# A change to a kernel

A Trainium2 kernel in raw Bass. Each change is traced through the code before it is run; then its result is given, and at the end why.

## The inputs

From the reference program:

~~~python
D_MODEL = 2048
BATCH = 1
SEQ = 256
DEPTH = 1
DEC_BATCH = 1
DEC_SEQ = 32
PAST_LEN = 256
CHUNK = 64
Q_BLOCK = 128
ROPE_THETA = 500000.0
EPS = 1e-6
A_HEADS = 8
A_KV_HEADS = 2
A_HEAD_DIM = 128
A_ROT = A_HEAD_DIM // 4
A_WIDTH = A_HEADS * A_HEAD_DIM
IDX_HEADS = 16
IDX_DIM = 64
IDX_ROT = IDX_DIM // 4
TOPK_MAX = 256
B_HEADS = 8
Q_LORA = 512
KV_LORA = 512
NOPE_DIM = 128
ROPE_DIM = 64
V_DIM = 128
B_WIDTH = B_HEADS * V_DIM
SPLIT_SIZES = (A_WIDTH, A_KV_HEADS * A_HEAD_DIM, A_KV_HEADS * A_HEAD_DIM, A_WIDTH,
               IDX_HEADS * IDX_DIM, IDX_DIM, IDX_HEADS,
               Q_LORA, KV_LORA, ROPE_DIM, B_WIDTH, 2 * D_MODEL)
PROJ_WIDTH = sum(SPLIT_SIZES)
kernel_name = 'dsa_mla_gated_hybrid_stream_step'
_drawn_inputs = setup_inputs
def setup_inputs(seed: int = 0) -> dict:
    key = jax.random.key(seed)
    ks = jax.random.split(key, 20)
    f32 = jnp.float32
    nrm = lambda k, shape, s: jax.random.normal(k, shape, f32) * s
    return {
        'x_prompt': nrm(ks[0], (BATCH, SEQ, D_MODEL), 1.0),
        'x_sample': nrm(ks[1], (DEC_BATCH, DEC_SEQ, D_MODEL), 1.0),
        'cache_a_k': nrm(ks[2], (DEPTH, DEC_BATCH, PAST_LEN, A_KV_HEADS, A_HEAD_DIM), 1.0),
        'cache_a_v': nrm(ks[3], (DEPTH, DEC_BATCH, PAST_LEN, A_KV_HEADS, A_HEAD_DIM), 1.0),
        'cache_idx_k': nrm(ks[4], (DEPTH, DEC_BATCH, PAST_LEN, IDX_DIM), 1.0),
        'cache_mla_ckv': nrm(ks[5], (DEPTH, DEC_BATCH, PAST_LEN, KV_LORA), 1.0),
        'cache_mla_krope': nrm(ks[6], (DEPTH, DEC_BATCH, PAST_LEN, ROPE_DIM), 1.0),
        'norm_g': 1.0 + nrm(ks[7], (DEPTH, D_MODEL), 0.01),
        'w_in': nrm(ks[8], (DEPTH, D_MODEL, PROJ_WIDTH), D_MODEL ** -0.5),
        'w_uq': nrm(ks[9], (DEPTH, Q_LORA, B_HEADS, NOPE_DIM + ROPE_DIM), Q_LORA ** -0.5),
        'q_norm_g': 1.0 + nrm(ks[10], (DEPTH, Q_LORA), 0.01),
        'kv_norm_g': 1.0 + nrm(ks[11], (DEPTH, KV_LORA), 0.01),
        'w_uk': nrm(ks[12], (DEPTH, KV_LORA, B_HEADS, NOPE_DIM), KV_LORA ** -0.5),
        'w_uv': nrm(ks[13], (DEPTH, KV_LORA, B_HEADS, V_DIM), KV_LORA ** -0.5),
        'w_o_a': nrm(ks[14], (DEPTH, A_WIDTH, D_MODEL), A_WIDTH ** -0.5),
        'w_o_b': nrm(ks[15], (DEPTH, B_WIDTH, D_MODEL), B_WIDTH ** -0.5),
        'w_out': nrm(ks[16], (DEPTH, D_MODEL, D_MODEL), D_MODEL ** -0.5),
        'final_g': 1.0 + nrm(ks[17], (D_MODEL,), 0.01),
    }
def setup_inputs(seed=0):
    import zlib
    import numpy as np
    out = dict(_drawn_inputs(seed))
    spreads = {}
    factors = {'cache_mla_krope': 3.687,
     'norm_g': 5.558,
     'q_norm_g': 8.0,
     'kv_norm_g': 5.511,
     'final_g': 5.651}
    for name, (base, spread) in spreads.items():
        noise = np.random.default_rng([zlib.crc32(name.encode()), seed]).standard_normal(out[name].shape)
        drawn = base * np.exp(spread * noise) if base else spread * noise
        out[name] = __import__('jax').numpy.asarray(drawn.astype(out[name].dtype))
    for name, factor in factors.items():
        out[name] = (out[name] * factor).astype(out[name].dtype)
    return out
~~~

## The kernel

This version passes the check below. Parts that the changes do not touch are left out, as marked.

~~~python
from contextlib import ExitStack
import numpy as np
import concourse.bass as bass
from concourse import mybir
F32 = mybir.dt.float32
F32R = mybir.dt.float32r
ALU = mybir.AluOpType
ACT = mybir.ActivationFunctionType
AX_X = mybir.AxisListType.X
P = 128
D_MODEL = 2048
SEQ, DEC, PAST = 256, 32, 256
NTOK = DEC + SEQ
NKEY = PAST + NTOK
# ... lines 15 to 20 left out
B_HEADS, NOPE, ROPE = 8, 128, 64
LORA = 512
KD = D_MODEL // P
KL = LORA // P
KH = KD // 2
# ... lines 26 to 31 left out
COL_AQ, COL_AK, COL_AV, COL_AGATE, COL_IQ, COL_IK, COL_IW, COL_CQ, COL_CKV, COL_KR, COL_BGATE, COL_MG, PROJ = (
    0, 1024, 1280, 1536, 2560, 3584, 3648, 3664, 4176, 4688, 4752, 5776, 9872)
TOK = [(0, DEC), (DEC, P), (DEC + P, P)]
NEW = PAST
PROMPT = PAST + DEC
# ... lines 37 to 39 left out
RAW = 4
G_SMALL, G_IQ, G_AK, G_AV, G_CQ, G_AQ, G_FILL_A, G_FILL_B, G_MG, G_GATE, G_END = 0, 1, 5, 6, 7, 11, 15, 19, 23, 31, 39
STEP_AK = 2 * G_AK
# ... lines 43 to 62 stand in the diff
    return {G_FILL_A: 8, G_FILL_B: 0, G_MG: 16}[max(g for g in (G_FILL_A, G_FILL_B, G_MG) if g <= group)] \
        + 2 * (group - max(g for g in (G_FILL_A, G_FILL_B, G_MG) if g <= group))
class Tally:
    def __init__(self, sem):
        self.sem, self.n, self.it, self.per = sem, 0, None, 0
    def add(self, ins):
        ins.then_inc(self.sem, 1)
# ... lines 70 to 74 left out
        self.it, self.per, self.start = it, per, self.n
    def leave(self, turns):
        assert self.n - self.start == self.per, (self.n - self.start, self.per)
        self.n, self.it = self.start + self.per * turns, None
def attention_units():
    units = []
# ... lines 81 to 88 stand in the diff
def filling(turn, units, filled):
    left = FILLING - filled
    return range(filled + turn * left // (units + 1), filled + (turn + 1) * left // (units + 1)) if turn >= 0 else ()
UNITS = attention_units()
# ... lines 93 to 99 stand in the diff
IDX_UNITS = indexer_units()
IDX_PIECES = 12
# ... lines 102 to 112 left out
def hybrid_layer(nc, d):
    def rows(ap, k):
        return ap.rearrange("(k p) n -> p k n", p=P)
    w_in = rows(d["w_in"], KD)
    w_uq = d["w_uq"].rearrange("(k p) n -> p k n", p=P)
    w_uk = d["w_uk"].rearrange("(k p) n -> p k n", p=P)
    w_uv = d["w_uv"].rearrange("(k p) n -> p k n", p=P)
# ... lines 120 to 123 left out
    with ctx:
        def sem(name):
            return ctx.enter_context(nc.semaphore(name))
        def at(name, shape, offset, dtype=F32):
            t = nc.alloc_sbuf_tensor_at(name, shape, dtype, offset=offset)
            end = offset + 4 * int(np.prod(shape[1:]))
            assert end <= nc.sbuf_usable_end, (name, end)
            return t, end
        def row(start, *parts):
            made = []
            for name, shape, *dtype in parts:
                t, start = at(name, shape, start, *dtype)
                start = -(-start // 32) * 32
                made.append(t)
            return (*made, start)
        (norm_g, x_hi, x_lo, small_t, raw, w_hi, w_lo, ident, ones, rope_tab, lora_g, small_u, x_rstd, o_base) = row(
            -(-nc.sbuf_base // 64) * 64,
            ("norm_g_sb", [P, KD]), ("x_hi", [P, KD, NTOK], F32R), ("x_lo", [P, KD, NTOK], F32R), ("small_t", [P, 16]),
            ("raw", [P, RAW, 2048]),
            ("w_hi", [P, 2, 2048], F32R), ("w_lo", [P, 2, 2048], F32R), ("ident_sb", [P, P]), ("ones", [P, P]),
            ("rope_sb", [P, 6, NTOK]), ("lora_g", [P, 2, KL]), ("small_u", [P, 12]),
# ... lines 145 to 147 left out
        o_t, arena = at("o_t", [P, 16, NTOK], o_base)
        z_stage, z_shuf, z_cos, sq_z, lat_var, lat_r, _ = row(
            o_base, ("z_stage", [P, 2, 2, NTOK]), ("z_shuf", [P, 2, NTOK]), ("z_cos", [P, 2, NTOK]),
            ("sq_z", [P, KL, NTOK]), ("lat_var", [P, 2, NTOK]), ("lat_r", [P, 2, NTOK]))
        og_lo, _ = at("og_lo", [P, 16, NTOK], o_base, F32R)
# ... lines 153 to 159 stand in the diff
                                               ("x_root", [P, NTOK]))
        assert d_end <= at_y
        probs_a, probs_ta, aq_t, ka_t, va_past, kv_tok, work, at_l = row(
# ... lines 163 to 165 left out
        cq_hi, cq_lo, ckv_tok, iw_tok, top8, ik_tok, kr_tok, _ = row(
# ... lines 167 to 169 left out
        relu_ring, _ = at("relu_ring", [P, 4, 512], at_l)
        k_past, idx_past, kr_past, _ = row(
            at_l + 32 * NTOK, ("k_past", [P, 2, 256]), ("idx_past", [P, 2, 2 * IDX_DIM]), ("kr_past", [P, 2, 2 * ROPE]))
        iq_t, _ = at("iq_t", [P, 8, NTOK], at_f)
        lora_z, _ = at("lora_z", [P, 2, KL, NTOK], at_f)
        ik_t, ik_z, kr_swap, _ = row(at_x, ("ik_t", [P, NKEY]), ("ik_z", [P, NTOK]), ("kr_swap", [P, NTOK]))
# ... lines 176 to 187 stand in the diff
            ("gate_x", [P, 2, 2, NTOK]), ("y_a", [P, 2, NTOK]), ("y_b", [P, 2, NTOK]))
        m_hi, m_lo = x_hi, x_lo
        h_tok, _ = at("h_tok", [P, 3, D_MODEL], at_f - 32 * NTOK)
        final_g, h_stage, h_sum, h_sq, h_ss, _ = row(
            at_y + 64 * NTOK, ("final_g_sb", [P, D_MODEL]), ("h_stage", [P, 2, 2, NTOK]),
            ("h_sum", [P, 2, 3, 256]), ("h_sq", [P, 256]), ("h_ss", [P, 3, 8]))
        ps = ctx.enter_context(nc.psum_tensor("ps", [P, 8, 512], F32))
# ... lines 195 to 200 left out
        raw_landed = [sem(f"raw_landed{i}") for i in range(RAW)]
        hi_done, lo_done, step_done = sem("hi_done"), sem("lo_done"), sem("step_done")
# ... lines 203 to 208 left out
        ckv_past_landed, res_landed, fg_landed = sem("ckv_past_landed"), sem("res_landed"), sem("fg_landed")
        xsq_done, xss_done, xsum_ready, xvar_done, xroot_done = (
            sem(n) for n in ("xsq_done", "xss_done", "xsum_ready", "xvar_done", "xroot_done"))
        xhi_done, xlo_done = sem("xhi_done"), sem("xlo_done")
        small_copied, roped, tr_ready, tr_copied = (sem(n) for n in ("small_copied", "roped", "tr_ready", "tr_copied"))
        idx_ready, relu_done, idx_added = sem("idx_ready"), sem("relu_done"), sem("idx_added")
        sq_done, sumsq_ready, lat_var_done, lat_root_done, lat_normed = (
            sem(n) for n in ("sq_done", "sumsq_ready", "lat_var_done", "lat_root_done", "lat_normed"))
        lat_hi, lat_lo, past_lat_ready, past_lat_hi, past_lat_lo, tok_ready, tok_copied = (
            sem(n) for n in ("lat_hi", "lat_lo", "past_lat_ready", "past_lat_hi", "past_lat_lo", "tok_ready",
                             "tok_copied"))
        h_weighted, h_rstd, h_ready_act = sem("h_weighted"), sem("h_rstd"), sem("h_ready_act")
        ones_set, h_cleared, gate_mixed = sem("ones_set"), sem("h_cleared"), sem("gate_mixed")
        scores_ready, scores_read, neg_ready, p_ready, pn_ready = (
# ... lines 223 to 228 stand in the diff
        y_read, m_done, merge_done = sem("y_read"), sem("m_done"), sem("merge_done")
        hT_copied, ht_ready, h_added, h_squared, h_ready = (
            sem(n) for n in ("hT_copied", "ht_ready", "h_added", "h_squared", "h_ready"))
        h_var_done, h_root_done = sem("h_var_done"), sem("h_root_done")
        dve_self = sem("dve_self")
        kv_out, ckv_out, y_out = sem("kv_out"), sem("ckv_out"), sem("y_out")
        block = ctx.enter_context(nc.Block())
        def landed(step, it=0):
            return 16 * (step // RAW + 1) - (16 if step % RAW < 2 else 0) + 16 * it
        @block.sync
        def _(sp):
            for q in range(4):
                ks = slice(QUARTER * q, QUARTER * q + QUARTER)
                dst = raw[:, q // 2, 1024 * (q % 2):1024 * (q % 2) + 1024].rearrange("p (k n) -> p k n", k=QUARTER)
# ... lines 243 to 249 stand in the diff
            def load_w_in(group, turns, col):
                with sp.Fori(0, turns) as it:
                    for j in range(4):
                        load(steps_of(group) + j, w_in[:, KH * (j % 2):KH * (j % 2) + KH,
                                                       bass.ds(it * 512 + (col + 256 * (j // 2)), 256)], it)
            for j in range(8):
                col = COL_IQ + 256 * (j // 2)
                load(steps_of(G_IQ) + j, w_in[:, KH * (j % 2):KH * (j % 2) + KH, col:col + 256])
            for j in range(4):
                col = COL_AK + 256 * (j // 2)
                load(STEP_AK + j, w_in[:, KH * (j % 2):KH * (j % 2) + KH, col:col + 256])
            load_w_in(G_CQ, 2, COL_CQ)
            load_w_in(G_AQ, 2, COL_AQ)
            load_w_in(G_FILL_A, 2, COL_MG + P * merge_tile(G_FILL_A))
# ... lines 264 to 274 stand in the diff
                for j in range(4):
                    w = (w_oa, w_ob)[j % 2]
                    load(STEP_Y + j, w[:, :, bass.ds(it * 512 + 256 * (j // 2), 256)], it)
# ... lines 278 to 281 left out
            for tt, half, by_act, count in ((1, 0, False, 1), (2, 0, True, 1), (1, 1, False, 2), (2, 1, True, 2),
                                            (0, 0, False, 3), (0, 1, False, 4)):
                (t0, n) = TOK[tt]
                if by_act:
                    sp.wait_ge(h_ready_act, count)
                else:
                    sp.wait_ge(h_ready, count)
                cols = slice(half * D_MODEL // 2, (half + 1) * D_MODEL // 2)
# ... lines 290 to 293 left out
        def _(pool):
# ... lines 295 to 311 left out
            pool.dma_start(va_past[:], rows(d["cache_a_v"], 2)).then_inc(va_landed, 16)
            pool.dma_start(ckv_past[:], rows(d["cache_mla_ckv"], 2)).then_inc(ckv_past_landed, 16)
# ... lines 314 to 320 left out
                pool.dma_start(out("new_krope"), kr_tok[0:n, tt, :]).then_inc(kv_out, 16)
            pool.wait_ge(tok_copied, 3)
# ... lines 323 to 328 stand in the diff
                pool.dma_start(h_tok[0:n, tt, :], src).then_inc(res_landed, 16)
            pool.dma_start(final_g[:], d["final_g"].rearrange("(a n) -> a n", a=1).partition_broadcast(P))\
                .then_inc(fg_landed, 16)
            pool.wait_ge(kv_out, 12 * 16)
            pool.wait_ge(ckv_out, 48)
        @block.tensor
        def _(pe):
            def three(out, hi, lo, x_h, x_l, first, last):
                nc.tensor.matmul(out, hi, x_h, start=first, stop=False)
# ... lines 338 to 344 stand in the diff
                cols = slice(m * P, (m + 1) * P)
                for k in ks:
                    last = three(pair(group)[:, m, :], hi[:, k, cols], lo[:, k, cols], x_h[:, KH * half + k, :],
                                 x_l[:, KH * half + k, :], half == 0 and k == 0, half == 1 and k == KH - 1)
                return last
            def half_group(step, group, half, x_h, x_l, it=0):
                for p in range(2):
                    pe.wait_ge(lo_done, 2 * (step + RAW * it) + p + 1)
                    ks = range(PIECE * p, PIECE * p + PIECE)
                    tile_part(step, group, half, 0, ks, x_h, x_l)
                    tile_part(step, group, half, 1, ks, x_h, x_l).then_inc(step_done, 1)
            def fill(first_group, part):
                for i in part:
                    group, piece, m, k = first_group + i // (4 * KH), i // KH % 4, i // PIECE % 2, i % PIECE
                    half, p = piece // 2, piece % 2
# ... lines 360 to 366 stand in the diff
                    if i % KH == KH - 1:
                        last.then_inc(step_done, 1)
# ... lines 369 to 380 left out
            for k in range(KD):
# ... lines 382 to 385 left out
                hi, lo = weights(half, KH)
# ... lines 387 to 463 left out
            pe.wait_ge(lat_normed, 2 * KL)
# ... lines 465 to 469 left out
            def scores(u):
                branch, kind, h = UNITS[u]
# ... lines 472 to 484 stand in the diff
            def turn_probs(u):
                pe.wait_ge(pn_ready, u + 1)
# ... lines 487 to 493 left out
            def values(u):
                branch, kind, h = UNITS[u]
                pe.wait_ge(pt_copied, u + 1)
# ... lines 497 to 516 stand in the diff
                    scores(u)
                for u in range(first, end):
# ... lines 519 to 532 left out
            pe.wait_ge(pair_read, G_FILL_B - 1)
            for j in range(4):
                step = STEP_UQ + j
                pe.wait_ge(lo_done, 2 * step + 2)
                hi, lo = weights(step, KL)
                for i in range(3):
                    n = 3 * j + i
                    if n >= 4:
                        pe.wait_ge(uq_copied, n - 3)
                    if n == 2:
                        pe.wait_ge(pair_read, G_FILL_B)
                    for k in range(KL):
# ... lines 545 to 594 stand in the diff
                    pe.wait_ge(pair_read, G_END - 1 + b)
                else:
                    pe.wait_ge(y_read, 2 * group + b - 1 + 4 * it)
                hi, lo = weights(step, KH)
                for p in range(2):
                    pe.wait_ge(lo_done, 2 * (step + RAW * it) + p + 1)
                    for m in range(2):
                        for k in range(PIECE * p, PIECE * p + PIECE):
                            cols = slice(m * P, (m + 1) * P)
                            last = three(ps[:, 2 - 2 * b + m, 0:NTOK], hi[:, k, cols], lo[:, k, cols],
                                         og_hi[:, 8 * b + k, :], og_lo[:, 8 * b + k, :], k == 0, k == KH - 1)
                    last.then_inc(step_done, 1)
# ... lines 607 to 643 left out
        def _(act):
# ... lines 645 to 652 stand in the diff
            def to_stage(group):
                act.wait_ge(step_done, 2 * steps_of(group) + 4)
# ... lines 655 to 661 left out
                nc.scalar.copy(z_slot(group), src).then_inc(pair_read, 1)
# ... lines 663 to 665 left out
            for q in range(4):
                cols = slice(1024 * (q % 2), 1024 * (q % 2) + 1024)
# ... lines 668 to 745 left out
            for tt, (_, n) in enumerate(TOK):
                act.wait_ge(tok_ready, tt + 1)
                nc.scalar.copy(ckv_tok[0:n, tt, :], ps[0:n, 4 + tt, :]).then_inc(tok_copied, 1)
            def exponentials(u):
                branch, kind, _ = UNITS[u]
                nk = KEYS[kind][1]
                act.wait_ge(neg_ready, u + 1)
                if branch == "A":
# ... lines 754 to 759 stand in the diff
                                     accum_out=sum_p[:, u % 3:u % 3 + 1]).then_inc(p_ready, 1)
            def copy_turned(u):
# ... lines 762 to 764 left out
                tiles = KEY_TILES[UNITS[u][1]]
                probs_t = (probs_ta, probs_tb)[u >= N_A]
# ... lines 767 to 769 left out
                if full < len(tiles):
                    nk = tiles[full][1]
                    last = nc.scalar.copy(probs_t[0:nk, u % 2, full, :], ps[0:nk, 6, full * P:(full + 1) * P])
                last.then_inc(pt_copied, 1)
            def merge_tanh(group, it=0):
                act.wait_ge(pair_read, group + 1 + 2 * it)
                tiles = merge_g[:, bass.ds(it * 4 + merge_tile(group), 2), :]
                nc.scalar.activation(tiles, tiles, ACT.Tanh, scale=0.5).then_inc(merge_done, 1)
# ... lines 778 to 784 stand in the diff
                        merge_tanh(group + i // (4 * KH))
# ... lines 786 to 801 left out
            attention(0, N_A, G_FILL_A, FILLED_A)
            act.wait_ge(kv_out, 12 * 16)
# ... lines 804 to 830 stand in the diff
            merge_tanh(G_MG)
# ... lines 832 to 900 left out
            for half in range(2):
                cols = slice(half * D_MODEL // 2, (half + 1) * D_MODEL // 2)
# ... lines 903 to 905 left out
        def _(dve):
            own = Tally(dve_self)
            def settled(ins):
                dve.wait_ge(dve_self, own.add(ins))
            def piece_lo(q, it=0):
# ... lines 911 to 917 stand in the diff
            def refine(r, v, t):
# ... lines 919 to 923 left out
            for q in range(4):
                piece_lo(q)
                for k in range(QUARTER * q, QUARTER * q + QUARTER):
                    dve.wait_ge(xhi_done, k + 1)
                    nc.vector.scalar_tensor_tensor(out=x_lo[:, k, :], in0=x_t[:, k, :], scalar=norm_g[:, k:k + 1],
                                                   in1=x_hi[:, k, :].bitcast(F32), op0=ALU.mult,
                                                   op1=ALU.subtract).then_inc(xlo_done, 1)
# ... lines 931 to 1117 left out
            def normalise(u):
                nk, i = KEYS[UNITS[u][1]][1], u % 3
# ... lines 1120 to 1124 left out
            def copy_out(u):
                branch, kind, h = UNITS[u]
                t0, n = TOK[kind]
# ... lines 1128 to 1143 stand in the diff
                        merge_scaled(group + i // (4 * KH))
            def attention(first, end, group, filled, late):
# ... lines 1146 to 1158 left out
                for turn in range(end - first - 2, end - first + 1):
                    if turn == end - first:
                        copy_out(end - 1)
# ... lines 1162 to 1169 stand in the diff
            settled(nc.vector.tensor_tensor(qr_swap[:], qr_swap[:], table(5, shape), ALU.mult))
            nc.vector.tensor_tensor(qr_t[:], qr_z[:], qr_swap[:], ALU.add).then_inc(q_roped, 1)
# ... lines 1172 to 1185 stand in the diff
            with dve.Fori(0, 3) as it:
                for j in range(2, 4):
                    for half in range(2):
                        split_lo(STEP_MG + 2 * j + half, it)
                    merge_scaled(G_MG + j - 1, it)
# ... lines 1191 to 1196 stand in the diff
                dve.wait_ge(gate_ready, group - G_GATE + 1 + 2 * it)
                t, x = gate_t[:, group % 2, :, :], gate_x[:, group % 2, :, :]
# ... lines 1199 to 1203 left out
            def gated_lo(group, it=0):
                dve.wait_ge(gated_hi_done, group - G_GATE + 1 + 2 * it)
                tiles = bass.ds(it * 4 + 2 * (group - G_GATE), 2)
                nc.vector.tensor_tensor(og_lo[:, tiles, :], gate_x[:, group % 2, :, :], og_hi[:, tiles, :].bitcast(F32),
                                        ALU.subtract).then_inc(gated_lo_done, 1)
# ... lines 1209 to 1258 left out
            def add_residual(j):
# ... lines 1260 to 1267 left out
                for tt, (_, n) in enumerate(TOK):
                    last = nc.vector.tensor_tensor(h_tok[0:n, tt, cols], h_sum[0:n, j % 2, tt, :],
# ... lines 1270 to 1300 left out
    for kind, (width, rot) in enumerate(((A_DIM, A_DIM // 4), (IDX_DIM, IDX_DIM // 4), (ROPE, ROPE))):
        half = rot // 2
# ... lines 1303 to 1313 left out
    for name, width in (("new_a_k", 256), ("new_a_v", 256), ("new_idx_k", IDX_DIM), ("new_ckv", LORA),
                        ("new_krope", ROPE))]
SHAPES = [(1, SEQ, D_MODEL), (1, DEC, D_MODEL)] + [
    (1, 1, n, *width) for n in (SEQ, DEC)
    for width in ((A_KV, A_DIM), (A_KV, A_DIM), (IDX_DIM,), (LORA,), (ROPE,))]
def kernel(**inputs):
# ... lines 1320 to 1327 left out
    arrays = {f"in_{k}": np.ascontiguousarray(np.asarray(inputs[k]).reshape(s)) for k, s in flat.items()}
# ... lines 1329 to 1331 left out
    for name in ("norm_g", "q_norm_g", "kv_norm_g"):
        arrays[f"in_{name}"] = np.ascontiguousarray(arrays[f"in_{name}"].reshape(-1, P).T)
    both = np.concatenate([arrays["in_x_sample"], arrays["in_x_prompt"]], axis=0)
    arrays["in_x_t"] = np.ascontiguousarray(both.T.reshape(KD, P, NTOK).transpose(1, 0, 2))
# ... lines 1336 to 1341 stand in the diff
    d = {k[3:]: nc.dram_tensor(k, a.shape, F32, kind="ExternalInput").ap() for k, a in arrays.items()}
    for name, shape in OUTPUTS:
# ... lines 1344 to 1347 left out
~~~

## The check

Each version is built for the chip and then run in the instruction-level simulator with its race detector on. The run must end, and the outputs must be finite and agree with the reference within bounds. A version can fail by a data race, a semaphore race, a deadlock, NaN or inf, wrong values, a read of memory that it has not written, or a refusal by the build. The simulator fills memory that was never written with NaN and refuses most reads of bytes that still belong to an earlier tile. The race detector takes semaphore waits and drains, with what follows from them, as order. Queue order serves between TensorE's matmuls and transposes, except in the row-tile case below; on another engine it does not order a compute instruction's write after an earlier compute instruction's read, whatever the distance. It also counts as data races, when nothing orders them, two engines on one PSUM bank and 32-partition quadrant, reads included; two matmuls from different row tiles of one tiling mode into one bank and quadrant; and two Pool instructions in which different Q7 cores both read or both write the same 16 partitions, the cores being counted from each operand's start partition. A wait on an engine's compute instruction covers its earlier compute instructions. Most reads of SBUF or PSUM bytes last written under another tensor's name are refused, padding included.

## Change 1, to the kernel above

~~~diff
--- before.py
+++ after.py
@@ -43,20 +43,27 @@
 STEP_CQ = 2 * G_CQ
 STEP_FILL_A = 2 * G_FILL_A
 STEP_UQ = 2 * G_FILL_B
-STEP_UK = STEP_UQ + 4
+STEP_UKT = STEP_UQ + 4
+STEP_UK = STEP_UKT + 2
 STEP_UV = STEP_UK + 2
 STEP_FILL_B = STEP_UV + 2
 LATE = STEP_FILL_B - STEP_UQ
-STEP_MG = STEP_FILL_B + 8
+STEP_UVR = STEP_FILL_B + 8
+STEP_MG = STEP_UVR + 2
 STEP_GATE = STEP_MG + 16
 STEP_Y = STEP_GATE + 16
 STEP_OUT = STEP_Y + 16
 def steps_of(group):
-    return 2 * group + (LATE if group >= G_FILL_B else 0)
+    return 2 * group + (LATE if group >= G_FILL_B else 0) + (2 if group >= G_MG else 0)
+DIRECT = (STEP_UKT, STEP_UKT + 1, STEP_UVR, STEP_UVR + 1)
+def pieces_done(q):
+    return 5 if q in (2 * STEP_UK, 2 * STEP_MG) else 1
+def freed_by(q):
+    return q - (7 if (q // 2) - 2 in DIRECT else 3)
 PIECE = KH // 2
 AHEAD = 2
 def piece_cols(q):
-    if STEP_UQ <= q // 2 < STEP_UK:
+    if STEP_UQ <= q // 2 < STEP_UKT:
         return slice(768 * (q % 2), 768 * (q % 2) + 768)
     return slice(1024 * (q % 2), 1024 * (q % 2) + 1024)
 def merge_tile(group):
@@ -81,8 +88,8 @@
     for g in range(A_KV):
         units.append(("A", 0, g))
         units += [("A", kind, h) for h in range(GRP * g, GRP * g + GRP) for kind in (1, 2)]
+    units += [("B", 0, g) for g in range(2)]
     for g in range(2):
-        units.append(("B", 0, g))
         units += [("B", kind, h) for h in range(4 * g, 4 * g + 4) for kind in (1, 2)]
     return units
 FILLING = 4 * 4 * KH
@@ -93,7 +100,7 @@
 N_A = sum(u[0] == "A" for u in UNITS)
 KEYS = [(0, PAST + DEC), (PROMPT, P), (PROMPT, 2 * P)]
 KEY_TILES = [[(0, P, 0), (P, P, 1), (2 * P, DEC, 2)], [(0, P, 3)], [(0, P, 3), (P, P, 4)]]
-V_TILES = [0, P, NEW, PROMPT, PROMPT + P]
+UK_BANKS = (0, 2, 3, 1)
 def indexer_units():
     return [(tt, tuple(range(h + odd, h + 2 * n, 2))) for tt, n in ((1, 4), (2, 2), (0, 1))
             for h in range(0, IDX_HEADS, 2 * n) for odd in range(2)]
@@ -153,7 +160,6 @@
         at_x = arena + 8 * NKEY
         at_f = at_x + 32 * NKEY
         at_y = at_f + 32 * NTOK
-        at_v = at_y + 32 * NTOK + 32 * NKEY + 16 * NTOK
         kr_t, _ = at("kr_t", [P, 2, NKEY], arena)
         x_t, _ = at("x_t", [P, KD, NTOK], at_y)
         x_sq, x_ss, x_var, x_root, d_end = row(at_x, ("x_sq", [P, KD, NTOK]), ("x_ss", [P, NTOK]), ("x_var", [P, NTOK]),
@@ -176,12 +182,18 @@
         ckv_hi, ckv_lo, _ = row(at_x, ("ckv_hi", [P, KL, NKEY], F32R), ("ckv_lo", [P, KL, NKEY], F32R))
         probs_b, probs_tb, p_end = row(at_x, ("probs_b", [P, AHEAD + 1, PAST + DEC]), ("probs_tb", [P, 2, 3, P]))
         assert p_end <= at_f - 32 * NTOK
-        qn_t, kb_t, qr_z, v_start = row(
-            at_y, ("qn_t", [P, 8, NTOK]), ("kb_t", [P, B_HEADS, NKEY]), ("qr_z", [P, 4, NTOK]))
-        assert v_start == at_v
+        qn_t, kb_t, qr_z, at_v = row(
+            at_y, ("qn_t", [P, 8, NTOK]), ("kb_t", [P, B_HEADS, SEQ]), ("qr_z", [P, 4, NTOK]))
         qr_t = qr_z
-        vb, _ = at("vb", [P, 5, 1024], at_v)
-        qr_swap, _ = at("qr_swap", [P, 4, NTOK], at_l + 32 * NTOK)
+        vb, v_end = at("vb", [P, 2, 1024], at_v)
+        qr_swap, at_q = at("qr_swap", [P, 4, NTOK], at_v)
+        q_abs, q_end = at("q_abs", [P, 2, LORA], at_q)
+        assert max(v_end, q_end) <= at_l
+        qa_hi, qa_lo, o_abs, a_end = row(at_l, ("qa_hi", [P, 2, KL, P], F32R), ("qa_lo", [P, 2, KL, P], F32R),
+                                         ("o_abs", [P, 2, P]))
+        o_lat, _ = at("o_lat", [P, 2, KL, P], at_l)
+        assert a_end <= at_l + 32 * NTOK
+        ckv_old, _ = at("ckv_old", [P, 2, LORA], at_l + 32 * NTOK + 4 * LORA)
         merge_g, _ = at("merge_g", [P, 32, NTOK], at_f - 32 * NTOK)
         og_hi, gate_t, gate_x, y_a, y_b, _ = row(
             at_y + 64 * NTOK, ("og_hi", [P, 16, NTOK], F32R), ("gate_t", [P, 2, 2, NTOK]),
@@ -223,6 +235,10 @@
             sem(n) for n in ("scores_ready", "scores_read", "neg_ready", "p_ready", "pn_ready"))
         pt_ready, pt_copied, o_ready, o_copied = (sem(n) for n in ("pt_ready", "pt_copied", "o_ready", "o_copied"))
         uq_ready, uq_copied, q_roped = sem("uq_ready"), sem("uq_copied"), sem("q_roped")
+        qabs_ready, qabs_copied, qat_ready, qa_hi_done, qa_lo_done = (
+            sem(n) for n in ("qabs_ready", "qabs_copied", "qat_ready", "qa_hi_done", "qa_lo_done"))
+        ckv_old_landed, oabs_ready, oabs_copied, oabs_turned = (
+            sem(n) for n in ("ckv_old_landed", "oabs_ready", "oabs_copied", "oabs_turned"))
         uk_ready, uk_copied, uv_ready, uv_copied = (sem(n) for n in ("uk_ready", "uk_copied", "uv_ready", "uv_copied"))
         gate_ready, gate_used, gated_hi_done, gated_lo_done = (
             sem(n) for n in ("gate_ready", "gate_used", "gated_hi_done", "gated_lo_done"))
@@ -243,7 +259,9 @@
                 sp.dma_start(dst, d["w_small"][:, ks, :]).then_inc(small_landed[q], 16)
                 sp.dma_start(x_t[:, ks, :], d["x_t"][:, ks, :]).then_inc(x_landed[q], 16)
             def load(step, src, it=0, part=slice(0, 2048)):
-                if step >= RAW:
+                if step - RAW in DIRECT and isinstance(it, int):
+                    sp.wait_ge(qabs_ready if step < STEP_FILL_B else oabs_ready, step % 2 + 1)
+                elif step >= RAW:
                     sp.wait_ge(lo_done, 2 * (step - RAW + 1 + RAW * it))
                 dst = raw[:, step % RAW, part].rearrange("p (k n) -> p k n", k=src.shape[1])
                 sp.dma_start(dst, src).then_inc(raw_landed[step % RAW], 16)
@@ -264,11 +282,18 @@
             for j in range(4):
                 load(STEP_UQ + j, w_uq[:, :, 384 * j:384 * j + 384], part=slice(0, 4 * 384))
             for j in range(2):
+                load(STEP_UKT + j, d["w_ukt"][:, 4 * j:4 * j + 4, :])
+            for j in range(2):
                 load(STEP_UK + j, w_uk[:, :, 512 * j:512 * j + 512])
             for j in range(2):
                 load(STEP_UV + j, w_uv[:, :, 512 * j:512 * j + 512])
             load_w_in(G_FILL_B, 2, COL_MG + P * merge_tile(G_FILL_B))
-            load_w_in(G_MG, 4, COL_MG + P * merge_tile(G_MG))
+            for j in range(2):
+                load(STEP_UVR + j, w_uv[:, :, 512 * j:512 * j + 512])
+            for j in range(4):
+                col = COL_MG + P * merge_tile(G_MG) + 256 * (j // 2)
+                load(STEP_MG + j, w_in[:, KH * (j % 2):KH * (j % 2) + KH, col:col + 256])
+            load_w_in(G_MG + 2, 3, COL_MG + P * merge_tile(G_MG + 2))
             load_w_in(G_GATE, 2, COL_AGATE)
             load_w_in(G_GATE + 4, 2, COL_BGATE)
             with sp.Fori(0, 4) as it:
@@ -323,6 +348,8 @@
             for tt, (t0, n) in enumerate(TOK):
                 dst = d["new_ckv_sample"] if tt == 0 else d["new_ckv_prompt"][t0 - DEC:t0 - DEC + n, :]
                 pool.dma_start(dst, ckv_tok[0:n, tt, :]).then_inc(ckv_out, 16)
+            pool.wait_ge(ckv_out, 48)
+            pool.dma_start(ckv_old[:], rows(d["cache_mla_ckv"], 2)).then_inc(ckv_old_landed, 16)
             pool.wait_ge(m_done, 8)
             for tt, (t0, n) in enumerate(TOK):
                 src = d["x_sample"] if tt == 0 else d["x_prompt"][t0 - DEC:t0 - DEC + n, :]
@@ -338,7 +365,7 @@
                 nc.tensor.matmul(out, hi, x_l, start=False, stop=False)
                 return nc.tensor.matmul(out, lo, x_h, start=False, stop=last)
             def weights(step, k):
-                cols = 1536 if STEP_UQ <= step < STEP_UK else 2048
+                cols = 1536 if STEP_UQ <= step < STEP_UKT else 2048
                 return [w[:, step % 2, 0:cols].rearrange("p (k n) -> p k n", k=k) for w in (w_hi, w_lo)]
             def tile_part(step, group, half, m, ks, x_h, x_l):
                 hi, lo = weights(step, KH)
@@ -360,7 +387,7 @@
                     if i % (4 * KH) == 0:
                         pe.wait_ge(pair_read, group - 1)
                         if group in (G_FILL_B, G_FILL_B + 1):
-                            pe.wait_ge(uv_copied, 10)
+                            pe.wait_ge(uv_copied, 4)
                     if i % KH == 0:
                         pe.wait_ge(lo_done, 2 * steps_of(group) + piece + 1)
                     last = tile_part(steps_of(group) + half, group, half, m, [PIECE * p + k], x_hi, x_lo)
@@ -472,13 +499,19 @@
                 (t0, n), (k0, nk), bank = TOK[kind], KEYS[kind], 4 + u % 2
                 if u >= 2:
                     pe.wait_ge(scores_read if UNITS[u - 2][0] == "A" else p_ready, u - 1)
+                if branch == "B" and kind == 0:
+                    for k in range(KL):
+                        three(ps[:, bank, 0:nk], qa_hi[:, h, k, :], qa_lo[:, h, k, :], ckv_hi[:, k, 0:nk], ckv_lo[:, k, 0:nk],
+                              k == 0, False)
                 for i, hh in enumerate(range(4 * h, 4 * h + 4) if kind == 0 else [h]):
                     out = ps[n * i:n * i + n, bank, 0:nk]
                     if branch == "A":
                         last = nc.tensor.matmul(out, aq_t[:, hh, t0:t0 + n], ka_t[:, hh // GRP, k0:k0 + nk],
                                                 start=True, stop=True)
                     else:
-                        nc.tensor.matmul(out, qn_t[:, hh, t0:t0 + n], kb_t[:, hh, k0:k0 + nk], start=True, stop=False)
+                        if kind:
+                            nc.tensor.matmul(out, qn_t[:, hh, t0:t0 + n], kb_t[:, hh, k0 - PROMPT:k0 - PROMPT + nk],
+                                             start=True, stop=False)
                         last = nc.tensor.matmul(out, qr_t[:, hh // 2, t0:t0 + n], kr_t[:, hh % 2, k0:k0 + nk],
                                                 start=False, stop=True)
                 last.then_inc(scores_ready, 1)
@@ -497,20 +530,24 @@
                 if u >= 1:
                     pe.wait_ge(o_copied, u)
                 tiles = KEY_TILES[kind]
-                heads = range(4 * h, 4 * h + 4) if branch == "B" and kind == 0 else [h]
-                width = P // len(heads)
                 probs_t = (probs_ta, probs_tb)[u >= N_A]
-                for i, hh in enumerate(heads):
-                    out = ps[:, 7, width * i:width * (i + 1)]
+                if branch == "B" and kind == 0:
+                    for k in range(KL):
+                        cols = slice(k * P, (k + 1) * P)
+                        for j, (_, nk, t) in enumerate(tiles):
+                            c = ckv_old[:, t, cols] if t < 2 else ckv_tok[0:nk, 0, cols]
+                            last = nc.tensor.matmul(ps[:, 7, cols], c, probs_t[0:nk, u % 2, j, :], start=j == 0,
+                                                    stop=j == len(tiles) - 1)
+                else:
                     for j, (_, nk, t) in enumerate(tiles):
                         if branch == "B":
-                            v = vb[0:nk, t, hh * P:(hh + 1) * P]
+                            v = vb[0:nk, t - 3, h * P:(h + 1) * P]
                         else:
                             g = h if kind == 0 else h // GRP
                             v = va_past[:, t, g * P:(g + 1) * P] if t < 2 else \
                                 kv_tok[0:nk, t - 2, (2 + g) * P:(3 + g) * P]
-                        last = nc.tensor.matmul(out, v, probs_t[0:nk, u % 2, j, width * i:width * (i + 1)],
-                                                start=j == 0, stop=j == len(tiles) - 1)
+                        last = nc.tensor.matmul(ps[:, 7, 0:P], v, probs_t[0:nk, u % 2, j, :], start=j == 0,
+                                                stop=j == len(tiles) - 1)
                 last.then_inc(o_ready, 1)
             def attention(first, end, group, filled):
                 for u in range(first, first + AHEAD):
@@ -545,50 +582,71 @@
                         cols = slice(i * P, (i + 1) * P)
                         last = three(ps[:, (n + 2) % 4, 0:NTOK], hi[:, k, cols], lo[:, k, cols], cq_hi[:, k, :], cq_lo[:, k, :], k == 0, k == KL - 1)
                     last.then_inc(uq_ready, 1)
-                pe.wait_ge(uq_ready, 3 * j + 3)
-                pe.sem_inc(step_done, 2)
+            pe.wait_ge(uq_copied, 11)
+            for j in range(2):
+                step = STEP_UKT + j
+                pe.wait_ge(raw_landed[step % RAW], landed(step))
+                turned = raw[:, step % RAW, :].rearrange("p (h n) -> p h n", h=4)
+                for i in range(4):
+                    last = nc.tensor.matmul(ps[DEC * i:DEC * i + DEC, 4 + j, :], qn_t[:, 4 * j + i, 0:DEC], turned[:, i, :],
+                                            start=True, stop=True)
+                last.then_inc(qabs_ready, 1)
+            def turn_q_abs():
+                pe.wait_ge(qabs_copied, 2)
+                for j in range(2):
+                    for k in range(KL):
+                        last = nc.tensor.transpose(ps[:, 6 + j, k * P:(k + 1) * P], q_abs[:, j, k * P:(k + 1) * P], ident[:])
+                    last.then_inc(qat_ready, 1)
+            prompt = slice(PROMPT, PROMPT + SEQ)
             for h in range(B_HEADS):
                 step = STEP_UK + h // 4
                 if h % 4 == 0:
                     pe.wait_ge(lo_done, 2 * step + 2)
-                if h < 2:
-                    pe.wait_ge(uq_copied, 10 + 2 * h)
-                else:
-                    pe.wait_ge(uk_copied, h - 1)
+                if h == 3:
+                    pe.wait_ge(uq_copied, 12)
+                elif h >= 4:
+                    pe.wait_ge(uk_copied, h - 3)
                 hi, lo = weights(step, KL)
                 cols = slice((h % 4) * P, (h % 4 + 1) * P)
                 for k in range(KL):
-                    for half in range(2):
-                        keys = slice(half * NKEY // 2, (half + 1) * NKEY // 2)
-                        last = three(ps[:, 2 - 2 * (h % 2) + half, 0:NKEY // 2], hi[:, k, cols], lo[:, k, cols],
-                                     ckv_hi[:, k, keys], ckv_lo[:, k, keys], k == 0, k == KL - 1)
+                    last = three(ps[:, UK_BANKS[h % 4], 0:SEQ], hi[:, k, cols], lo[:, k, cols], ckv_hi[:, k, prompt],
+                                 ckv_lo[:, k, prompt], k == 0, k == KL - 1)
                 last.then_inc(uk_ready, 1)
-                if h % 4 == 3:
-                    pe.wait_ge(uk_ready, h + 1)
-                    pe.sem_inc(step_done, 2)
-            for n in range(10):
-                step, w = STEP_UV + n // 5, n % 5
+                if h == 1:
+                    turn_q_abs()
+            for n in range(4):
+                step, w = STEP_UV + n // 2, n % 2
                 if w == 0:
                     pe.wait_ge(lo_done, 2 * step + 2)
-                if n < 4:
-                    pe.wait_ge(uk_copied, B_HEADS - 1 + n // 2)
-                else:
-                    pe.wait_ge(uv_copied, n - 3)
+                pe.wait_ge(uk_copied, 5 + n)
                 hi, lo = weights(step, KL)
-                keys = slice(V_TILES[w], V_TILES[w] + P)
+                keys = slice(PROMPT + P * w, PROMPT + P * w + P)
+                out = ps[:, UK_BANKS[n], :]
                 for k in range(KL):
-                    nc.tensor.matmul(ps[:, (n + 2) % 4, :], ckv_hi[:, k, keys], hi[:, k, :], start=k == 0, stop=False)
-                    nc.tensor.matmul(ps[:, (n + 2) % 4, :], ckv_hi[:, k, keys], lo[:, k, :], start=False, stop=False)
-                    last = nc.tensor.matmul(ps[:, (n + 2) % 4, :], ckv_lo[:, k, keys], hi[:, k, :],
-                                            start=False, stop=k == KL - 1)
+                    nc.tensor.matmul(out, ckv_hi[:, k, keys], hi[:, k, :], start=k == 0, stop=False)
+                    nc.tensor.matmul(out, ckv_hi[:, k, keys], lo[:, k, :], start=False, stop=False)
+                    last = nc.tensor.matmul(out, ckv_lo[:, k, keys], hi[:, k, :], start=False, stop=k == KL - 1)
                 last.then_inc(uv_ready, 1)
-                if w == 4:
-                    pe.wait_ge(uv_ready, n + 1)
-                    pe.sem_inc(step_done, 2)
             pe.wait_ge(q_roped, 1)
-            pe.wait_ge(uk_copied, B_HEADS)
+            pe.wait_ge(qa_lo_done, 2)
+            pe.wait_ge(ckv_old_landed, 16)
             attention(N_A, len(UNITS), G_FILL_B, 0)
+            for j in range(2):
+                step = STEP_UVR + j
+                pe.wait_ge(raw_landed[step % RAW], landed(step))
+                raw_uv = raw[:, step % RAW, :].rearrange("p (k n) -> p k n", k=KL)
+                for k in range(KL):
+                    for i in range(4):
+                        last = nc.tensor.matmul(ps[DEC * i:DEC * i + DEC, 4 + j, 0:P], o_lat[:, j, k, DEC * i:DEC * i + DEC],
+                                                raw_uv[:, k, P * i:P * i + P], start=k == 0, stop=k == KL - 1)
+                        if k == i == 0:
+                            last.then_inc(step_done, 2)
+                last.then_inc(oabs_ready, 1)
             w_in_groups(G_MG, 4)
+            pe.wait_ge(oabs_copied, 2)
+            for j in range(2):
+                last = nc.tensor.transpose(ps[:, 6, j * P:(j + 1) * P], o_abs[:, j, :], ident[:])
+            last.then_inc(oabs_turned, 1)
             w_in_groups(G_GATE, 4)
             def branch_out(step, group, b, it=0):
                 if isinstance(it, int) and group == 0:
@@ -645,8 +703,8 @@
             def piece_hi(q, it=0):
                 step, cols = q // 2, piece_cols(q)
                 act.wait_ge(raw_landed[step % RAW], landed(step, it))
-                act.wait_ge(step_done, q - 3 + 2 * RAW * it)
-                nc.scalar.copy(w_hi[:, step % 2, cols], raw[:, step % RAW, cols]).then_inc(hi_done, 1)
+                act.wait_ge(step_done, freed_by(q) + 2 * RAW * it)
+                nc.scalar.copy(w_hi[:, step % 2, cols], raw[:, step % RAW, cols]).then_inc(hi_done, pieces_done(q))
             def split_hi(step, it=0):
                 for p in range(2):
                     piece_hi(2 * step + p, it)
@@ -754,6 +812,7 @@
                     dst = src = probs_a[:, u % 3, 0:nk]
                 else:
                     act.wait_ge(pt_ready, u - 2)
+                    act.wait_ge(scores_ready, N_A + 2)
                     dst, src = probs_b[:, u % 3, 0:nk], ps[:, 4 + u % 2, 0:nk]
                 nc.scalar.activation(dst, src, ACT.Exp, bias=neg_mx[:, u % 3:u % 3 + 1],
                                      scale=A_SCALE if branch == "A" else B_SCALE,
@@ -778,7 +837,8 @@
             def next_hi(group, part):
                 for i in part:
                     if i % KH == KH - 1:
-                        piece_hi(2 * steps_of(group) + i // KH + 4)
+                        q = 2 * steps_of(group) + i // KH + 4
+                        piece_hi(q + 4 if q >= 2 * STEP_UVR else q)
             def tanh_of(group, part):
                 for i in part:
                     if i % (4 * KH) == 4 * KH - 1:
@@ -804,27 +864,37 @@
             act.wait_ge(ckv_out, 48)
             act.wait_ge(o_ready, N_A)
             for j in range(4):
-                for i in range(3):
+                for i in range(2):
                     n = 3 * j + i
                     act.wait_ge(uq_ready, n + 1)
-                    if i == 2:
-                        split_hi(STEP_UQ + 2 + j)
-                    if i < 2:
-                        nc.scalar.copy(qn_t[:, 2 * j + i, :], ps[:, (n + 2) % 4, 0:NTOK]).then_inc(uq_copied, 1)
-                    else:
-                        nc.scalar.copy(qr_z[:, j, :], ps[:, (n + 2) % 4, 0:NTOK])
-                        for a, b in ((0, 32), (32, 0), (64, 96), (96, 64)):
-                            last = nc.scalar.copy(qr_swap[a:a + 32, j, :], ps[b:b + 32, (n + 2) % 4, 0:NTOK])
-                        last.then_inc(uq_copied, 1)
+                    nc.scalar.copy(qn_t[:, 2 * j + i, :], ps[:, (n + 2) % 4, 0:NTOK]).then_inc(uq_copied, 1)
+                bank = (3 * j + 4) % 4
+                act.wait_ge(uq_ready, 3 * j + 3)
+                nc.scalar.sem_inc(step_done, 2)
+                if j < 2:
+                    split_hi(STEP_UQ + 2 + j)
+                if j == 2:
+                    split_hi(STEP_UK)
+                nc.scalar.copy(qr_z[:, j, :], ps[:, bank, 0:NTOK])
+                for a, b in ((0, 32), (32, 0), (64, 96), (96, 64)):
+                    last = nc.scalar.copy(qr_swap[a:a + 32, j, :], ps[b:b + 32, bank, 0:NTOK])
+                last.then_inc(uq_copied, 1)
+            split_hi(STEP_UK + 1)
             for h in range(B_HEADS):
                 act.wait_ge(uk_ready, h + 1)
-                nc.scalar.copy(kb_t[:, h, :].rearrange("p (a t) -> p a t", a=2),
-                               ps[:, 2 - 2 * (h % 2):4 - 2 * (h % 2), 0:NKEY // 2]).then_inc(uk_copied, 1)
+                nc.scalar.copy(kb_t[:, h, :], ps[:, UK_BANKS[h % 4], 0:SEQ]).then_inc(uk_copied, 1)
+                if h == 1:
+                    for j in range(2):
+                        act.wait_ge(qat_ready, j + 1)
+                        nc.scalar.copy(qa_hi[:, j, :, :], ps[:, 6 + j, :].rearrange("p (k q) -> p k q", k=KL))\
+                            .then_inc(qa_hi_done, 1)
                 if h % 4 == 3:
+                    nc.scalar.sem_inc(step_done, 6 if h == 3 else 2)
                     split_hi(STEP_UV + h // 4)
             for half in range(2):
+                act.wait_ge(uv_ready, 2 * half + 2)
+                nc.scalar.sem_inc(step_done, 2)
                 split_hi(STEP_FILL_B + half)
-            act.wait_ge(uv_ready, 10)
             attention(N_A, len(UNITS), G_FILL_B, 0)
             for half in range(2):
                 split_hi(STEP_MG + 2 + half)
@@ -911,7 +981,8 @@
                 step, cols = q // 2, piece_cols(q)
                 dve.wait_ge(hi_done, q + 1 + 2 * RAW * it)
                 nc.vector.tensor_tensor(w_lo[:, step % 2, cols], raw[:, step % RAW, cols],
-                                        w_hi[:, step % 2, cols].bitcast(F32), ALU.subtract).then_inc(lo_done, 1)
+                                        w_hi[:, step % 2, cols].bitcast(F32), ALU.subtract)\
+                    .then_inc(lo_done, pieces_done(q))
             def split_lo(step, it=0):
                 for p in range(2):
                     piece_lo(2 * step + p, it)
@@ -1128,16 +1199,18 @@
                 base = 0 if branch == "A" else 8
                 out = ps[:, 7, 0:P]
                 dve.wait_ge(o_ready, u + 1)
-                if kind == 0:
-                    ins = nc.vector.tensor_copy(o_t[:, base + 4 * h:base + 4 * h + 4, 0:DEC],
-                                                out.rearrange("p (h t) -> p h t", h=4))
+                if branch == "B" and kind == 0:
+                    ins = nc.vector.tensor_copy(o_lat[:, h, :, :], ps[:, 7, :].rearrange("p (k q) -> p k q", k=KL))
+                elif kind == 0:
+                    ins = nc.vector.tensor_copy(o_t[:, 4 * h:4 * h + 4, 0:DEC], out.rearrange("p (h t) -> p h t", h=4))
                 else:
                     ins = nc.vector.tensor_copy(o_t[:, base + h, t0:t0 + n], out)
                 ins.then_inc(o_copied, 1)
             def after(group, part):
                 for i in part:
                     if i % KH == KH - 1:
-                        piece_lo(2 * steps_of(group) + i // KH + 4)
+                        q = 2 * steps_of(group) + i // KH + 4
+                        piece_lo(q + 4 if q >= 2 * STEP_UVR else q)
                     if i % (4 * KH) == 4 * KH - 1:
                         if group == G_FILL_A:
                             dve.wait_ge(lat_lo, 2)
@@ -1162,8 +1235,17 @@
                     after(group, filling(turn, end - first, filled))
             after(G_FILL_A, range(FILLED_A))
             attention(0, N_A, G_FILL_A, FILLED_A, late={0: cq_low, 2: ckv_low})
-            for j in range(2, 6):
+            for j in range(2, 4):
                 split_lo(STEP_UQ + j)
+            split_lo(STEP_UK)
+            for j in range(2):
+                dve.wait_ge(qabs_ready, j + 1)
+                nc.vector.tensor_copy(q_abs[:, j, :], ps[:, 4 + j, :]).then_inc(qabs_copied, 1)
+            split_lo(STEP_UK + 1)
+            for j in range(2):
+                dve.wait_ge(qa_hi_done, j + 1)
+                nc.vector.tensor_tensor(qa_lo[:, j, :, :], ps[:, 6 + j, :].rearrange("p (k q) -> p k q", k=KL),
+                                        qa_hi[:, j, :, :].bitcast(F32), ALU.subtract).then_inc(qa_lo_done, 1)
             dve.wait_ge(uq_copied, 12)
             shape = [P, 4, NTOK]
             settled(nc.vector.tensor_tensor(qr_z[:], qr_z[:], table(4, shape), ALU.mult))
@@ -1172,14 +1254,16 @@
             for half in range(2):
                 split_lo(STEP_UV + half)
             dve.wait_ge(q_roped, 1)
-            dve.wait_ge(ckv_out, 48)
-            for n in range(10):
+            for n in range(4):
                 dve.wait_ge(uv_ready, n + 1)
-                nc.vector.tensor_copy(vb[:, n % 5, 512 * (n // 5):512 * (n // 5) + 512], ps[:, (n + 2) % 4, :])\
+                nc.vector.tensor_copy(vb[:, n % 2, 512 * (n // 2):512 * (n // 2) + 512], ps[:, UK_BANKS[n], :])\
                     .then_inc(uv_copied, 1)
-                if n == 7:
+                if n == 2:
                     split_lo(STEP_FILL_B)
             attention(N_A, len(UNITS), G_FILL_B, 0, late={0: lambda: split_lo(STEP_FILL_B + 1)})
+            for j in range(2):
+                dve.wait_ge(oabs_ready, j + 1)
+                nc.vector.tensor_copy(o_abs[:, j, :], ps[:, 4 + j, 0:P]).then_inc(oabs_copied, 1)
             for half in range(2):
                 split_lo(STEP_MG + 2 + half)
             merge_scaled(G_MG)
@@ -1191,6 +1275,10 @@
             for half in range(2):
                 split_lo(STEP_GATE + half)
             merge_scaled(G_GATE - 1)
+            dve.wait_ge(oabs_turned, 1)
+            for j in range(2):
+                nc.vector.tensor_copy(o_t[:, 8 + 4 * j:12 + 4 * j, 0:DEC],
+                                      ps[:, 6, j * P:(j + 1) * P].rearrange("p (h t) -> p h t", h=4))
             def gate_scaled(group, it=0):
                 scaled(gate_x[:, group % 2, :, :], pair(group), group, it)
             def gated(group, it=0):
@@ -1336,6 +1424,8 @@
     w = arrays["in_w_in"]
     first = np.concatenate([w[:, COL_IK:COL_IK + P], w[:, COL_KR:COL_KR + P]], axis=1)
     arrays["in_w_small"] = np.ascontiguousarray(first.reshape(KD, P, 2 * P).transpose(1, 0, 2))
+    uk = arrays["in_w_uk"].reshape(LORA, B_HEADS, NOPE)
+    arrays["in_w_ukt"] = np.ascontiguousarray(uk.transpose(2, 1, 0))
     arrays["in_ident"] = np.eye(P, dtype=np.float32)
     arrays["in_rope_tab"] = rope_tables()
     nc = bacc.Bacc("TRN2", target_bir_lowering=False, num_devices=1)
~~~

### Trace

1. The hunks in order.
- Constants: steps UKT, UVR, `DIRECT`, `pieces_done`, `freed_by`, `steps_of`.
- Units: both ("B", 0, g) move to the front; `V_TILES` becomes `UK_BANKS`.
- SBUF: `kb_t` and `vb` shrink, `qr_swap` moves, and `q_abs`, `qa_hi`, `qa_lo`, `o_abs`, `o_lat`, `ckv_old` appear.
- Eight-odd new semaphores (qabs, qat, qa_hi, qa_lo, ckv_old, oabs).
- SP: waits in `load`; loads of UKT and UVR; MG peeled by one turn. Pool: the `ckv_old` load.
- PE: fill gate 4, absorbed scores, latent values, banks 4 and 5 for q_abs, 6 and 7 for its turn, UK/UV on banks 0-3, the UVR stage, the turn of `o_abs`.
- ACT and DVE: matching copies, `step_done` increments moved to ACT, `uv_ready` 10 and DVE's `ckv_out` wait gone.
- Host: `w_ukt`.

2. Step numbers. STEP_UQ = 38, UKT = 42, UK = 44, UV = 46, FILL_B = 48, UVR = 56, MG = 58, GATE = 74. `steps_of(19)` = 48, `steps_of(23)` = 58, `steps_of(31)` = 62+12 = 74. All agree. `load_w_in(G_MG + 2, 3, ...)` covers 62..73.

3. Do `hi_done` and `lo_done` stay aligned when 42, 43 and 56, 57 are never split? After q=83 the count is 84; q=88 adds 5, giving 89 = q+1. After q=111 it is 112; q=116 adds 5, giving 117. In `next_hi`, i//KH = 11 gives q=111, and 12 gives 112, remapped to 116; 15 gives 119. `after` does the same. Aligned. A compute instruction here increments by 5, and one matmul by 2. The Trainium skill lists compute semaphores with 1; `then_inc` takes a value and the DMAs pass 16, but the printed lines do not prove larger compute values. A small build risk remains.

4. `step_done` by hand. It is 76 after step 37. ACT adds 2 after each `uq_ready` 3j+3: 78, 80, 82, 84. q=80 needs 77 at j=0. q=88 needs 88-7 = 81, with 82 present at j=2. q=90, 91 need 83, 84. At h=3 it adds 6, giving 90; q=92, 93 need 89, 90. At h=7, 92; q=94, 95 need 91, 92. The halves give 94 and 96 against 94 and 96. Fill reaches 112; q=116 needs 109, present after 13 fill pieces. UVR adds 2+2, giving 116; q=120 needs 117, the first MG piece; `merge_scaled(G_MG)` needs 120. Every count matches the w_hi slot freed.

5. Two engines now increment `step_done`. Can a PE increment pass before an ACT one that it should follow? ACT's first ones follow `uq_ready`, behind all earlier PE increments. The last ACT one (to 96) follows `uv_ready` 4. PE's first fill increment waits for `lo_done` 97 and `uv_copied` 4, which do not name ACT's increment. If `scores(N_A + 2)` precedes the fill, its wait on `p_ready` 19 follows ACT's attention and orders it. The turn loop is left out (519-532). ACT's own waits for 95 and 96 stand after its own increments, so the values gate correctly either way. Only a detector complaint remains possible.

6. Raw slots. Load 46 and 47 wait for `qabs_ready` 1, 2: the PE readers of slots 2, 3. Load 60, 61 wait for `oabs_ready` 1, 2. Load 56 waits for `lo_done` 106 (step 52 done); 62 waits for 118 + 8·it. PE waits `landed(42)` = 176, the eleventh load of slot 2, and `landed(56)` = 224, the fourteenth of slot 0. Closed.

7. Deadlock. SP 44 needs `lo_done` 82, from split 40 after ACT j=0. ACT's split 44 at j=2 needs only that. PE's UKT needs `uq_copied` 11, which ACT posts in j=3 (n=10). DVE does split 44, then the q_abs copies; PE h=0,1 need `lo_done` 90, then `turn_q_abs` needs `qabs_copied` 2. ACT copies h=0,1, then waits for `qat_ready`. DVE's split 45 follows ACT's, made before h=0. Split 46 on ACT needs load 46, behind `qabs_ready`. DVE's split 48 at n=2 needs ACT's after `uv_ready` 2. No cycle.

8. PSUM. UQ's n=8..11 use banks 2, 3, 0, 1. UK h=0 takes bank 0 (n=10, `uq_copied` 11), h=1 bank 2, h=2 bank 3, h=3 bank 1 with `uq_copied` 12. h=4 waits for `uk_copied` 1, same bank as h=0. UV n waits 5+n, which is the copy of head 4+n. Banks 6 and 7: ACT reads bank 6, DVE reads it after `qa_hi_done` 1, while ACT reads bank 7. DVE's earlier bank 7 `copy_out` precedes `qabs_copied`. Scores on 4, 5 follow `qa_lo_done` 2. UVR on 4, 5 follows `values` of the last unit, hence `p_ready` and `pn_ready`.

9. Interleaved groups: in UVR, `start=k == 0` for four i in one bank. Does one clear another? The Trainium skill's PSUM page makes the zero region a bank by 32-partition quadrants; the outputs are separate quadrants at full K. In scores the 128-row group sets the bits and the rope matmuls add with start=False. In `values`, each 128-column group finishes before the next start. Correct.

10. Overlays near at_x. `ckv_hi` and `ckv_lo` take 2·8704 = 17408 bytes, all of at_x..at_f, and `probs_b` sits on `ckv_hi`. The absorbed scores now read it within attention. Can ACT's exponential of unit 18 overwrite it while scores 19 reads? `act.wait_ge(scores_ready, N_A + 2)` holds it until both kind-0 units are done, and no later unit reads ckv. `merge_g` tiles 0..7 also lie there; their writes follow fill `step_done`, behind scores(19) on PE. The removed `uv_ready` 10 wait is replaced.

11. Overlays near at_y. `qr_z` ends at at_y+22016 = at_v. `qr_swap` is 4608 bytes, `q_abs` ends at +8704, `vb` at +8192. `vb` writes follow `q_roped` and `uv_ready` 1, behind the turning of q_abs on PE. The earlier A tensors are finished behind `kv_out` 192 and `o_ready` N_A on ACT, then `uq_copied` and `qabs_ready`. The assertion against at_l rests on left-out shapes.

12. Overlays at at_l. `qa_hi` 4096 + `qa_lo` 4096 + `o_abs` 1024 = 9216 = 32·NTOK, exactly the bound. `o_lat` covers `qa_hi`; its first write follows `o_ready` 19, after scores 18 and 19. `ckv_old` begins 4·LORA = 2048 bytes after at_l+32·NTOK, which suits `ckv_tok` rows tt = 1, 2 if `ckv_tok` starts there (line left out). Pool waits for `ckv_out` 48, so those rows have been sent. `ckv_tok[0:32, 0, :]` survives because `qr_swap` left that place. PE waits for `ckv_old_landed` 16.

13. Values. `w_ukt` is (128, 8, 512), giving q_abs rows (head, token); turned, they meet ckv over four latent tiles, with hi and lo parts. Keys 0:288 match cache then sample. Prompt `kb_t` uses k0-PROMPT; `vb` uses t-3 in {0, 1}, and n%2, n//2 match token tile and head half. `o_lat` times w_uv gives (head, token) by value; the turn gives `o_t` heads 8+4j+i. `uk_copied` 8 is reached at UV n=3, before any prompt score.

14. `o_t` for branch B sample columns is now written by DVE just before the gates. Does a DVE read follow unordered? Tiles 8.. are gated from group G_GATE+4, whose matmuls need `lo_done` increments issued after these copies, and `gate_ready` follows. `o_abs` and `gate_x` may share bytes; DVE waits for `oabs_turned` first.

15. Weighing: no certain fault. Residual risks are the mixed-engine `step_done` increments, the increment of 5, and left-out offsets. The riskiest new access is the read of `ckv_hi` under `probs_b`, closed by `act.wait_ge(scores_ready, N_A + 2)`. The forecast is a pass.

Verdict before the run: it passes the check (chance of passing: 77 in 100).

### Result

The version passed the check. It also gave the right result on a Trainium2 chip.

## Why change 1 passed

A near version failed with a semaphore race:

~~~text
SemaphoreRace: DVE (I-7581) increments semaphore 105:lo_done from 84 to 88 and is not ordered after SP (I-325)'s wait for it >= 82, which can be met by DVE (I-7574) (incremented it to 81), DVE (I-7576) (incremented it to 82) and also by this update: on hardware the wait may pass after either.
~~~

From that version to this one (the hunks that bear on the fault; 7 others are left out):

~~~diff
--- before.py
+++ after.py
@@ -57,4 +57,6 @@
     return 2 * group + (LATE if group >= G_FILL_B else 0) + (2 if group >= G_MG else 0)
 DIRECT = (STEP_UKT, STEP_UKT + 1, STEP_UVR, STEP_UVR + 1)
+def pieces_done(q):
+    return 5 if q in (2 * STEP_UK, 2 * STEP_MG) else 1
 def freed_by(q):
     return q - (7 if (q // 2) - 2 in DIRECT else 3)
@@ -701,5 +705,5 @@
                 act.wait_ge(raw_landed[step % RAW], landed(step, it))
                 act.wait_ge(step_done, freed_by(q) + 2 * RAW * it)
-                nc.scalar.copy(w_hi[:, step % 2, cols], raw[:, step % RAW, cols]).then_inc(hi_done, 1)
+                nc.scalar.copy(w_hi[:, step % 2, cols], raw[:, step % RAW, cols]).then_inc(hi_done, pieces_done(q))
             def split_hi(step, it=0):
                 for p in range(2):
@@ -873,5 +875,4 @@
                     split_hi(STEP_UQ + 2 + j)
                 if j == 2:
-                    nc.scalar.sem_inc(hi_done, 4)
                     split_hi(STEP_UK)
                 nc.scalar.copy(qr_z[:, j, :], ps[:, bank, 0:NTOK])
@@ -980,5 +982,6 @@
                 dve.wait_ge(hi_done, q + 1 + 2 * RAW * it)
                 nc.vector.tensor_tensor(w_lo[:, step % 2, cols], raw[:, step % RAW, cols],
-                                        w_hi[:, step % 2, cols].bitcast(F32), ALU.subtract).then_inc(lo_done, 1)
+                                        w_hi[:, step % 2, cols].bitcast(F32), ALU.subtract)\
+                    .then_inc(lo_done, pieces_done(q))
             def split_lo(step, it=0):
                 for p in range(2):
@@ -1237,9 +1238,7 @@
             for j in range(2, 4):
                 split_lo(STEP_UQ + j)
-            nc.vector.sem_inc(lo_done, 4)
             split_lo(STEP_UK)
             for j in range(2):
                 dve.wait_ge(qabs_ready, j + 1)
-                nc.vector.sem_inc(step_done, 2)
                 nc.vector.tensor_copy(q_abs[:, j, :], ps[:, 4 + j, :]).then_inc(qabs_copied, 1)
             split_lo(STEP_UK + 1)
~~~

The delicate place is the jump of `lo_done` over the unsplit steps 42 and 43. The near version did it with a bare `nc.vector.sem_inc(lo_done, 4)` before `split_lo(STEP_UK)`. SP's load of step 44 waits for `lo_done` 2·(44-4+1) = 82, meaning that step 40 has been split. Nothing made the bare update, 84 to 88, wait for SP to pass that wait or for the increments that the wait counts, so the detector reports it as a third update that can meet it. The update would be safe if it were ordered after the wait that it can meet, or after the increments that this wait counts. It does not name the ordinary increments to 83 and 84, which the printed code does not order after that wait either; they sit on DVE compute instructions behind the one to 82. The Trainium skill's PSUM page adds that a sequencer-only increment can fire before earlier engine work completes; with 80 present, an early +4 gives 84, and SP could overwrite raw bytes still being read (not run).

This version puts the jump on the piece itself: `.then_inc(lo_done, pieces_done(q))`, 5 at q = 88. That piece waits for `hi_done` 89; ACT's copy behind it waits for `raw_landed` of step 44, and SP issues that load only after its wait for 82. The order is therefore closed for the wait for 82. Step 45's load waits for 84, and the piece at q = 88 does not depend on that wait; there the 84 comes from an earlier DVE compute instruction. `hi_done` gets the same form. The remaining `nc.scalar.sem_inc(step_done, ...)` calls stand behind waits on `uq_ready`, `uk_ready` or `uv_ready`.

The trace in hindsight. Step 3 met the deciding place and recounted 84 to 89 and 112 to 117 correctly, but it asked only whether the totals align. It did not ask whether each jump is ordered after SP's waits or after the increments that they count, for 82 at step 44, which is what the near version got wrong. Steps 4 and 6 to 9 hold on recount.

The result settles step 3's doubt, "the printed lines do not prove larger compute values", and step 5's doubt about two engines raising `step_done`. Step 5's order, the bound at `at_l` in step 11, the start of `ckv_tok` in step 12 and the gate order in step 14 rested partly on left-out lines.

To carry over. When a change makes a counting semaphore skip numbers, check the order as well as the totals: put the jump on the compute instruction whose completion it counts, behind the earlier increments of its engine, or on a `sem_inc` behind a wait that covers the earlier increments, and not on a bare `sem_inc` that can fire before them and meet a wait such as the one for 82 here.
